# A change to a kernel

A Trainium2 kernel in raw Bass for eight cores. Each change is traced through the code before it is run; then its result is given, and at the end why.

## The inputs

From the reference program:

~~~python
D_MODEL = 1024
BATCH = 8
SEQ = 2048
DEPTH = 1
DEC_BATCH = 128
DEC_SEQ = 8
PAST_LEN = 16384
PAGE_SIZE = 128
D_CONV = D_MODEL
CONV_WIDTH = 3
POOL_WINDOWS = (2, 4, 8, 16)
N_POOL_GROUPS = len(POOL_WINDOWS)
D_POOL = D_MODEL
POOL_GROUP = D_POOL // N_POOL_GROUPS
POOL_BUF = max(POOL_WINDOWS) - 1
D_FF = 4 * D_MODEL
D_IN_ALL = 3 * D_CONV + D_POOL + 2 * D_MODEL
EPS = 1e-6
kernel_name = "gated_conv_pool_hybrid_step"
def setup_inputs(seed: int = 0) -> dict:
    key = jax.random.key(seed)
    ks = jax.random.split(key, 16)
    n = jax.random.normal
    f32 = jnp.float32
    return {
        "x_prompt": n(ks[0], (BATCH, SEQ, D_MODEL), f32),
        "x_sample": n(ks[1], (DEC_BATCH, DEC_SEQ, D_MODEL), f32),
        "state_conv": n(ks[2], (DEPTH, DEC_BATCH, CONV_WIDTH - 1, D_CONV), f32),
        "state_pool": n(ks[3], (DEPTH, DEC_BATCH, POOL_BUF, D_POOL), f32),
        "g_pre_mix": 1.0 + 0.05 * n(ks[4], (DEPTH, D_MODEL), f32),
        "w_in": n(ks[5], (DEPTH, D_MODEL, D_IN_ALL), f32) * D_MODEL ** -0.5,
        "b_gate": 0.1 * n(ks[6], (DEPTH, 2 * D_MODEL), f32),
        "w_conv": n(ks[7], (DEPTH, CONV_WIDTH, D_CONV), f32) * CONV_WIDTH ** -0.5,
        "w_out_conv": n(ks[8], (DEPTH, D_CONV, D_MODEL), f32) * D_CONV ** -0.5,
        "w_pool_group": n(ks[9], (DEPTH, N_POOL_GROUPS, POOL_GROUP, POOL_GROUP), f32) * POOL_GROUP ** -0.5,
        "pool_scale": 1.0 + 0.05 * n(ks[10], (DEPTH, D_POOL), f32),
        "w_o": n(ks[11], (DEPTH, D_MODEL, D_MODEL), f32) * D_MODEL ** -0.5,
        "g_post_mix": 1.0 + 0.05 * n(ks[12], (DEPTH, D_MODEL), f32),
        "g_pre_mlp": 1.0 + 0.05 * n(ks[13], (DEPTH, D_MODEL), f32),
        "w_up": n(ks[14], (DEPTH, D_MODEL, D_FF), f32) * D_MODEL ** -0.5,
        "w_down": n(ks[15], (DEPTH, D_FF, D_MODEL), f32) * D_FF ** -0.5,
        "g_post_mlp": 1.0 + 0.05 * n(jax.random.fold_in(key, 99), (DEPTH, D_MODEL), f32),
    }
~~~

## The kernel

This version passes the check below. Parts that the changes do not touch are left out, as marked.

~~~python
import numpy as np
from contextlib import ExitStack
import concourse.bass as bass
import concourse.mybir as mybir
from concourse.bass_utils import run_bass_kernel_spmd
F32 = mybir.dt.float32
BF16 = mybir.dt.bfloat16
ALU = mybir.AluOpType
AF = mybir.ActivationFunctionType
SZ = {F32: 4, BF16: 2}
D = 1024
KC = 8
EPS = 1e-6
NCORES = 8
POOL_W = (2, 4, 8, 16)
NP = 2048
NT = 17
TGS = [(0, 512, "p"), (512, 512, "p"), (1024, 512, "p"), (1536, 512, "p"), (2048, 128, "s")]
HTG = [(0, 1), (2, 3, 4)]
HBASE = [0, 1024]
XN_POOL = frozenset(range(1, 8))
NSTAT = 63
O_H = 0
O_A = 34816
O_PL = O_A + 18432
O_T = O_PL + 9216
O_SPT = O_T + 24832
O_M = O_SPT + 7680
O_S = O_M + 18432
AR_BYTES = 210112
NCH = 33
O_W = 138432
LOW = 8
O_WPG = O_W + NCH * 2048
SLOT = {}
for _j in range(8):
    for _c in range(3):
        SLOT[("a", 0, _j, _c)] = 8 + 3 * _j + _c
for _j, _s in enumerate((17, 20, 23, 26, 29, 16, 19, 22)):
# ... lines 40 to 45 left out
def half_of(tg):
    return 0 if tg < 2 else 1
def conv_no(j, tg):
    return 2 * j + tg if tg < 2 else 16 + 3 * j + (tg - 2)
def mix_no(m, tg):
    return 2 * m + tg if tg < 2 else 16 + 3 * m + (tg - 2)
def tile_group(i):
    return i // 4
def program_order():
    s = []
    def weights(*keys):
        for key in keys:
            s.append(("w", key))
    def sums_up(half, b):
        s.append(("ws", half, b))
    s.append(("setup",))
    for i in range(4):
        s.append(("xload", i))
    weights(*[("a", 0, 0, c) for c in range(3)], ("a", 0, 1, 0), ("a", 0, 1, 1))
    s.append(("warm", 22))
    s.append(("xnorm", 0))
    s.append(("xnorm", 1))
    weights(("a", 0, 1, 2), ("a", 0, 2, 0))
    s.append(("xtr", 0))
    s.append(("xnorm", 2))
    weights(("a", 0, 2, 1), ("a", 0, 2, 2))
    for i in range(4, 8):
        s.append(("xload", i))
    s.append(("xtr", 1))
    s.append(("xnorm", 3))
    s.append(("xtr", 2))
    s.append(("cbanks", ((0, 0),)))
    for lo, c in ((0, 0), (128, 0), (256, 0), (0, 1)):
        s.append(("cmm", 0, 0, lo, lo + 128, (c,)))
    s.append(("xtr", 3))
    s.append(("cmm", 0, 0, 128, 256, (1,)))
    s.append(("cmm", 0, 0, 256, 384, (1,)))
    for q in range(4):
        s.append(("cmm", 0, 0, 128 * q, 128 * q + 128, (2,) if q < 3 else (0, 1, 2)))
    s.append(("cew", 0, 0))
    s.append(("cbanks", ((1, 0),)))
    s.append(("cmm", 1, 0, 0, 512, (0, 1, 2)))
    s.append(("xnorm", 4))
    s.append(("cew", 1, 0))
    s.append(("xnorm", 5))
    weights(*[("a", 0, 3, c) for c in range(3)])
    for i in range(8, 11):
        s.append(("xload", i))
    s.append(("cbanks", ((2, 0),)))
    s.append(("cmm", 2, 0, 0, 512, (0, 1, 2)))
    s.append(("xtr", 4))
    s.append(("xtr", 5))
    s.append(("xnorm", 6))
    s.append(("cew", 2, 0))
    s.append(("xnorm", 7))
    weights(*[("a", 0, j, c) for j in range(4, 8) for c in range(3)])
    s.append(("wpg",))
    s.append(("cbanks", ((0, 1), (1, 1))))
    for q in range(4):
        for j in range(2):
            s.append(("cmm", j, 1, 128 * q, 128 * q + 128, (0, 1, 2)))
        if q < 2:
            s.append(("xtr", 6 + q))
    s.append(("cew", 0, 1))
    s.append(("cew", 1, 1))
    def conv(j, tg):
        s.append(("cbanks", ((j, tg),)))
        s.append(("cmm", j, tg, 0, TGS[tg][1], (0, 1, 2)))
        s.append(("cew", j, tg))
    weights(("u", 0, 0), ("m", 0, 0))
    conv(2, 1)
    ahead = {0: [("u", 0, 1)], 2: [("m", 0, 1)], 4: [("m", 0, 2), ("u", 0, 2)], 6: [("m", 0, 3)], 8: [("m", 0, 4)]}
    for n, (j, tg) in enumerate((j, tg) for j in range(3, 8) for tg in (0, 1)):
        weights(*ahead.get(n, ()))
        if n < 9:
            s.append(("xnorm", 8 + n))
            if 11 + n < NT:
                s.append(("xload", 11 + n))
        conv(j, tg)
        if n > 0:
            s.append(("xtr", 7 + n))
        if n == 1:
            s.append(("late_setup",))
    weights(("u", 0, 3))
    s.append(("b0_loads",))
    for i in range(3):
        s.append(("xr", i))
    for j in range(2):
        for tg in HTG[0]:
# ... lines 135 to 138 left out
        for tg in HTG[0]:
# ... lines 140 to 146 left out
        for tg in HTG[1]:
# ... lines 148 to 156 left out
        for tg in HTG[1]:
# ... lines 158 to 163 left out
        for tg in HTG[1]:
# ... lines 165 to 246 left out
        for key in ((1, 3), (3, 0), (3, 1), (3, 2), (3, 3)) if half == 1 else ():
# ... lines 248 to 264 left out
class Banks:
    def __init__(self):
        self.now = 0
        self.rest = [0] * 8
        self.held = set()
        self.freed = [()] * 8
        self.of = {}
        self.wait = {}
    def touch(self, b):
        self.now += 1
        self.rest[b] = self.now
    def take(self, key, after, hold=False):
        b = min((i for i in range(8) if i not in self.held), key=lambda i: self.rest[i])
        self.give(key, b, after)
        if hold:
            self.held.add(b)
    def take_pair(self, key, after):
        b = min(range(0, 8, 2), key=lambda i: max(self.rest[i], self.rest[i + 1]))
        self.give(key, b, after)
        self.give(key + (1,), b + 1, after)
    def give(self, key, b, after):
        self.touch(b)
        self.of[key], self.wait[key] = b, self.freed[b]
        self.freed[b] = after
    def end(self, *keys):
        for key in keys:
            self.held.discard(self.of[key])
            self.touch(self.of[key])
def plan_banks(order):
    B = Banks()
    for u in order:
        kind, a = u[0], u[1:]
        if kind == "warm":
            B.take(("warm",), ())
        elif kind == "xtr":
            B.take(("xtr", a[0]), (("evT", a[0]),))
            B.end(("xtr", a[0]))
        elif kind == "cbanks":
            for j, tg in a[0]:
                for c, end in enumerate(("xv", "z", "Ap")):
                    B.take(("conv", j, tg, c), ((end, conv_no(j, tg)),))
        elif kind == "cew":
            B.end(*[("conv", a[0], a[1], c) for c in (0, 1, 2)])
        elif kind == "u":
            B.take(("u",) + a, (("uc",) + a,))
            B.end(("u",) + a)
        elif kind == "m":
            for c, end in enumerate(("sig", "sig", "mA", "mB")):
                B.take(("m",) + a + (c,), ((end, mix_no(*a), c) if c < 2 else (end, mix_no(*a)),))
            B.end(*[("m",) + a + (c,) for c in range(4)])
        elif kind == "mixout":
            B.take_pair(("o", a[0]), (("mixn", a[0]),))
        elif kind == "first":
            B.end(("o", a[0]), ("o", a[0], 1))
        elif kind == "new":
            half, b, part = a
            for e in range(2):
                n = 2 * b + e
                if part == 1:
# ... lines 324 to 368 left out
def prod(xs):
    r = 1
    for x in xs:
        r *= int(x)
    return r
class Events:
    def __init__(self, nc, stack, known):
        self.nc, self.stack, self.known = nc, stack, known
        self.sems, self.count, self.value = {}, {}, {}
    def sem(self, name):
        if name not in self.sems:
            self.sems[name] = self.stack.enter_context(self.nc.semaphore(name))
        return self.sems[name]
    def up(self, name, by, event):
        self.count[name] = self.count.get(name, 0) + by
        self.value[event] = (name, self.count[name])
        return self.sem(name), by
    def tick(self, engine, *event):
        return self.up(engine + "_done", 1, event)
    def land(self, buffer, *event):
        return self.up("dma_" + buffer, 16, event)
    def at(self, *event):
        name, value = self.known[event] if self.known is not None else ("pe_done", 1)
        return self.sem(name), value
class Waiter:
    def __init__(self, eng):
        self.eng = eng
        self.seen = {}
    def wait_ge(self, sem, value):
        if self.seen.get(sem.name, 0) < value:
            self.seen[sem.name] = value
            self.eng.wait_ge(sem, value)
def view(t, boff, dt, shape):
    n = prod(shape)
    e0 = boff // 2
    ap = t[:, e0:e0 + n * SZ[dt] // 2]
    if dt != BF16:
        ap = ap.bitcast(dt)
    if len(shape) == 2:
        ap = ap.rearrange("p (a b) -> p a b", b=shape[1])
    elif len(shape) == 3:
        ap = ap.rearrange("p (a b c) -> p a b c", b=shape[1], c=shape[2])
    return ap
def write_program(nc, known):
    def din(name, shape):
        return nc.dram_tensor(name, list(shape), F32, kind="ExternalInput").ap()
    def dout(name, shape):
        return nc.dram_tensor(name, list(shape), F32, kind="ExternalOutput").ap()
# ... lines 417 to 438 left out
    x1_d = nc.dram_tensor("x1_d", [NT, 128, D], F32, kind="Internal").ap()
    def x_rows(i):
        return x_p[i * 128:(i + 1) * 128, :] if i < 16 else x_s[:, :]
    def y_rows(i):
        return y_p[i * 128:(i + 1) * 128, :] if i < 16 else y_s[:, :]
    def to_all(v):
        return bass.AP(v.tensor, 0, [[0, 128], [1, D]])
    stack = ExitStack()
    with stack:
        sb = lambda name, shape, dt: stack.enter_context(nc.sbuf_tensor(name, shape, dt))
        AR = sb("AR", [128, AR_BYTES // 2], BF16)
        IDB = sb("IDB", [128, 128], BF16)
        CS = sb("CS", [128, 72], F32)
        STAT = sb("STAT", [128, 64], F32)
        ZO = sb("ZO", [128, KC, 2], F32)
        UO = sb("UO", [128, KC, 15], F32)
        SCT = sb("SCT", [128, KC, 32], F32)
        FAC = sb("FAC", [128, 5, 16], F32)
        PS = stack.enter_context(nc.psum_tensor("PS", [128, 8, 512], F32))
        EV = Events(nc, stack, known)
        at, tick, land = EV.at, EV.tick, EV.land
        ORDER = program_order()
        BANK = plan_banks(ORDER)
        def arv(off, dt, shape):
            return view(AR, off, dt, shape)
        HH = [arv(O_H, BF16, [KC, 1024]), arv(O_H + 16384, BF16, [KC, 1152])]
        WPG = arv(O_WPG, BF16, [4, 2, 256])
        def hk(k, a, b):
            h = 0 if a < 1024 else 1
            return HH[h][:, k, a - HBASE[h]:b - HBASE[h]]
        def h_tile(i):
            h = 0 if i < 8 else 1
            l = i * 128 - HBASE[h]
            return HH[h][:, :, l:l + 128]
# ... lines 473 to 475 left out
        C_BG, C_WC, C_PS, C_GM, C_EPS = 0, 16, 40, 48, 64
        def cs(col, n=1):
            return CS[:, col:col + n]
        stat_col = {}
        def stat(*key):
            if key not in stat_col:
                stat_col[key] = len(stat_col) % NSTAT
            return STAT[:, stat_col[key]:stat_col[key] + 1]
# ... lines 484 to 499 left out
        def bank(*key):
            return PS[:, BANK.of[key], :]
        def pair(*key):
            return bass.AP(PS, BANK.of[key] * 512, [[4096, 128], [1, D]])
        XS = [arv(O_M + i * 4096, F32, [D]) for i in range(11)]
        Z = [arv(O_T + i * 4112, F32, [1028]) for i in range(2)]
        ZX = arv(O_SPT, F32, [1028])
        ZSX = [arv(O_T + 8224 + i * 640, F32, [16, 10]) for i in range(2)]
        XV = [arv(O_T + 9504 + i * 2048, F32, [512]) for i in range(2)]
        TCV = [arv(O_T + 13600 + i * 2048, F32, [512]) for i in range(2)]
        XN = [arv(O_T + 17696 + i * 2048, BF16, [D]) for i in range(3)]
        UC = [arv(O_T + i * 2112, F32, [527]) for i in range(3)]
        S1 = [arv(O_T + 6336 + i * 2048, F32, [512]) for i in range(2)]
        S2 = [arv(O_T + 10432 + i * 2048, F32, [512]) for i in range(2)]
        USX = [arv(O_T + 14528 + i * 1472, F32, [16, 23]) for i in range(2)]
        TMPC = arv(O_T + 17472, F32, [16])
        PB = arv(O_T + 17536, F32, [527])
        QB = arv(O_T + 19648, F32, [527])
        PSX = arv(O_T + 21760, F32, [16, 23])
        QSX = arv(O_T + 23232, F32, [16, 23])
        SPT = arv(O_SPT, F32, [KC, 240])
        IDF = arv(O_T + 9504, F32, [128])
        o = O_S + 5376
        GPM = arv(o + 16384, F32, [D])
        GPL = arv(o + 20480, F32, [D])
        XR = [[o + i * 4096 for i in range(3)],
              [143360, 147456, 76992, 81088, 85184, 55296, 38912, 47104, 63488]]
        MT = [[o + 12288, O_S], [68800, O_S]]
        HN = [[o + 24576 + i * 2048 for i in range(5)], [89280, 91328, 72896, 74944]]
        def xr(i):
            return arv(XR[0][i % 3] if i < 8 else XR[1][i - 8], F32, [D])
        def mt(i, dt):
            return arv(MT[i // 8 if i < 16 else 1][i % 2], dt, [D])
        def hn_slot(i):
            return i % 5 if i < 8 else i % 4
        def hn(i):
            return arv(HN[0 if i < 8 else 1][hn_slot(i)], BF16, [D])
        def conv_w(h, j, c):
            off = SLOT[("a", 0, j, c)] if h == 0 else SLOT[("a", 1, j)] + c
            return arv(O_W + off * 2048, BF16, [KC, 128])
        def w_chunk(key, c):
            return arv(O_W + (SLOT[key] + c) * 2048, BF16, [KC, 128])
        def w_out(nh):
            return arv(O_W + SLOT[("o", nh)] * 2048, BF16, [KC, 512])
        def w_rows(key):
            if key[0] == "a":
                return (w_a[key[2]][:, key[3]:key[3] + 1, :], 1) if key[1] == 0 else (w_a[key[2]], 3)
            if key[0] == "u":
                return w_u[key[2]], 2
            if key[0] == "m":
                return w_m[key[2]], 3
            return w_o[key[1]], 4
        W0, W1, W2, W3 = (144576 + i * 16384 for i in range(4))
        O_Y = 100352
        LAY = [
# ... lines 555 to 565 left out
        GPO = arv(0, F32, [D])
        XL = (4096, 8192, 12288, 43008, 47104, 75776, 79872, 38912,
              8192, 43008, 47104, 75776, 79872, 34816, 38912, 67584, 4096)
        SMT = arv(12288, F32, [D])
        SA = arv(133120, BF16, [32, 128])
        JUNK = arv(141312, BF16, [D])
        HF = [slice(0, 512), slice(512, 1024)]
        def act_at(u, q, n=1):
            return arv(O_A + (u // 8) * 32768 + q * 8192 + (u % 8) * 1024, BF16, [n * 512])
        def hq(half, q):
            return HH[half][:, 4 * (q // 2):4 * (q // 2) + 4, (q % 2) * 512:(q % 2) * 512 + 512]
        def ts_at(half, i):
            return arv(LAY[half]["ts"] + i * 4096, BF16, [4, 512])
        def up_raw(half, b, i):
            L = LAY[half]
            return arv(L["raw"][b % 3] + i * 2048 if i < 3 else L["a22"][b % 4], BF16, [8, 128])
        def up_sum(half, b, i):
            L = LAY[half]
            if i == 1:
                return up_raw(half, b, 2) if L["s1"] is None else arv(L["s1"][b % 2], BF16, [8, 128])
            return arv(L["ws"][b % 2][i - 2], BF16, [8, 128])
        def ubuf(half, kind, n):
            base, turns = {"p": (0, 2), "q": (2, 3), "c": (5, 2), "t": (7, 2)}[kind]
            return arv(LAY[half]["u"][base + n % turns], F32, [512])
        def bq(half, q, u, n=1):
            return arv(LAY[half]["b"][q] + u * 1024, BF16, [n * 512])
        def y_at(u, n=1):
            return arv(O_Y + u * 1024, BF16, [n * 512])
        def xl_at(i):
            return arv(XL[i], F32, [D])
        def t1v(half, i, side=None):
            off = LAY[half]["t1"][i]
            return arv(off, F32, [D]) if side is None else arv(off + side * 2048, F32, [512])
        def cr2v(half, i):
            return arv(LAY[half]["cr2"][i], F32, [512])
        def cl2v(half, i):
            return arv(LAY[half]["cl2"][i], F32, [512])
        def z_buffer(j, tg):
            return ZX if (half_of(tg), j) == (0, 2) else Z[j % 2]
        u_prompt = [u[1:] for u in ORDER if u[0] == "u" and TGS[u[2]][2] == "p"]
        u_place = {ju: n for n, ju in enumerate(u_prompt)}
        def uc_buffer(j, tg):
            return UC[u_place[j, tg] % 3]
        def tensor_program(e):
            w = Waiter(e)
            def bank_free(*key):
                for event in BANK.wait[key]:
                    w.wait_ge(*at(*event))
            def conv_products(j, tg, lo, hi, blocks):
                h, c0 = half_of(tg), TGS[tg][0]
                for i in range((c0 + lo) // 128, (c0 + hi + 127) // 128):
                    w.wait_ge(*at("evT", i))
                for c in blocks:
# ... lines 619 to 622 left out
                    for k in range(KC):
                        mm = e.matmul(bank("conv", j, tg, c)[:, lo:hi], wt[:, k, :], hk(k, c0 + lo, c0 + hi),
                                      start=(k == 0), stop=(k == KC - 1))
                    mm.then_inc(*tick("pe", "conv", conv_no(j, tg), c))
            def pool_product(j, tg):
                h, (c0, n, kind) = half_of(tg), TGS[tg]
                bank_free("u", j, tg)
                w.wait_ge(*at("w", ("u", h, j // 2)))
                wt = w_chunk(("u", h, j // 2), j % 2)
                for k in range(KC):
                    mm = e.matmul(bank("u", j, tg)[:, 0:n], wt[:, k, :], hk(k, c0, c0 + n),
                                  start=(k == 0), stop=(k == KC - 1))
                mm.then_inc(*tick("pe", "u", j, tg))
            def mix_products(m, tg):
# ... lines 637 to 646 left out
                bank_free("m", m, tg, 2)
                w.wait_ge(*at("Ap", conv_no(7, tg)))
                for k in range(KC):
                    mm = e.matmul(bank("m", m, tg, 2)[:, 0:n], w_chunk(("m", h, m), 0)[:, k, :],
# ... lines 651 to 659 left out
            def out_product(i):
                l = i * 128 - HBASE[0 if i < 8 else 1]
                w.wait_ge(*at("merge", mix_no(7, tile_group(i))))
                for nh in range(2):
                    bank_free(*(("o", i) + ((1,) if nh else ())))
                    w.wait_ge(*at("w", ("o", nh)))
                    for k in range(KC):
                        mm = e.matmul(PS[:, BANK.of["o", i] + nh, :], mgT[:, k, l:l + 128], w_out(nh)[:, k, :],
                                      start=(k == 0), stop=(k == KC - 1))
                    mm.then_inc(*tick("pe", "mix", i, nh))
            def up_product(b, wt, src, first):
                for k in range(4):
                    mm = e.matmul(PS[:, b, :], wt[:, k, :], src[:, k, :], start=(first and k == 0), stop=(k == 3),
                                  skip_group_check=True)
                return mm
# ... lines 675 to 721 left out
            def up_sample(b):
                bank_free("s", b)
                w.wait_ge(*at("up1", 1, b))
                w.wait_ge(*at("turned", 16))
                for fi in range(4):
                    f, second = fi // 2, fi % 2
                    for k in range(KC):
                        wt = up_raw(1, b, 2 * second + k // 4)
                        mm = e.matmul(bank("s", b)[:, fi * 128:(fi + 1) * 128], wt[:, 4 * f + k % 4, :],
                                      hk(k, 2048, 2176), start=(fi == 0 and k == 0), stop=(k == KC - 1),
                                      skip_group_check=True)
                mm.then_inc(*tick("pe", "Ms", b))
            def down(to, lhs, i, half, q, us, first, end):
                for n in us:
                    mm = e.matmul(PS[:, to, :], lhs(n)[:, i * 128:(i + 1) * 128], bq(half, q, n),
                                  start=(first and n == us[0]), stop=(end and n == us[-1]), skip_group_check=True)
                return mm
            def down_sample(to, odd, q, pc, first, end):
                for n in range(4 * pc, 4 * pc + 4):
                    mm = e.matmul(PS[:, to, :], SA[:, 2 * n + odd, :], bq(1, q, n), start=(first and n == 0),
                                  stop=(end and n == 15))
                return mm
            def acts(q):
                return lambda n: act_at(n, q)
# ... lines 746 to 821 left out
            def down_6(half):
                for pc in range(4):
                    w.wait_ge(*at("b0b", half, pc))
                    w.wait_ge(*at("a0", half, 1))
                    for i in range(4):
                        if pc == 0:
                            w.wait_ge(*at("P1", half, i))
                        mm = down(BANK.of["db", half, i], acts(0), i, half, 0, range(4 * pc, 4 * pc + 4), False, pc == 3)
                        if pc == 3:
                            mm.then_inc(*tick("pe", "D6", half, i))
            def down_7(half):
                w.wait_ge(*at("b1", half, 3))
                w.wait_ge(*at("a2", half, 1))
                for i in range(4):
                    w.wait_ge(*at("C12", half, i))
                    mm = down(BANK.of["db", half, i], acts(2), i, half, 1, range(16), False, True)
                    mm.then_inc(*tick("pe", "D7", half, i))
            def down_4(half):
                w.wait_ge(*at("b2", half, 3))
                w.wait_ge(*at("rq3", half, 15))
                for i in range(4):
                    w.wait_ge(*at("C22", half, i))
                    mm = down(BANK.of["db", half, i], acts(3), i, half, 2, range(16), False, True)
                    mm.then_inc(*tick("pe", "D4", half, i))
# ... lines 846 to 889 left out
        def scalar_program(e):
            w = Waiter(e)
            def square_sum(junk, x, ss, *event):
                e.activation(junk, x, AF.Square, accum_out=ss).then_inc(*tick("act", "sq", *event))
                w.wait_ge(*at("sq", *event))
                e.activation(ss, ss, AF.Sqrt, bias=cs(C_EPS), scale=1.0 / D).then_inc(*tick("act", "root", *event))
            def conv(j, tg):
                h, (c0, n, kind), no = half_of(tg), TGS[tg], conv_no(j, tg)
                l0 = c0 - HBASE[h]
                xv, tcv = XV[no % 2], TCV[no % 2]
                if kind == "p":
                    zb = z_buffer(j, tg)
                    taps, x_v, x_b, t_v = zb[:, l0:l0 + n], xv[:, 0:n], bank("conv", j, tg, 0)[:, 0:n], tcv[:, 0:n]
                    if tg == 2:
                        w.wait_ge(*at("cv2", conv_no(j - 2, 3) if j > 1 else conv_no(7, 1)))
                        e.activation(zb[:, 0:2], ZO[:, j, :], AF.Identity).then_inc(*tick("act", "z_edge", j, tg))
                else:
                    zb = ZSX[j % 2]
                    sw = lambda ap: ap[:, 0:n].rearrange("p (s t) -> p s t", t=8)
                    taps, x_v, x_b, t_v = zb[:, :, 0:8], sw(xv), sw(bank("conv", j, tg, 0)), sw(tcv)
                    if j == 0:
                        w.wait_ge(*at("stc"))
                    if j > 1:
                        w.wait_ge(*at("cv2", conv_no(j - 2, 4)))
                    e.activation(zb[:, :, 0:2], SCT[:, j, :].rearrange("p (s t) -> p s t", t=2),
                                 AF.Identity).then_inc(*tick("act", "z_edge", j, tg))
                if tg == 2 and j == 0:
                    w.wait_ge(*at("merge", mix_no(7, 1)))
                if no > 1:
                    w.wait_ge(*at("z", no - 2))
                w.wait_ge(*at("conv", no, 0))
                e.activation(x_v, x_b, AF.Identity).then_inc(*tick("act", "xv", no))
                w.wait_ge(*at("const"))
                if no > 1:
                    w.wait_ge(*at("Ap", no - 2))
                if tg in (2, 4):
                    w.wait_ge(*at("z_edge", j, tg))
                w.wait_ge(*at("z", no))
                e.activation(t_v, taps, AF.Identity, scale=cs(C_WC + j)).then_inc(*tick("act", "cv0", no))
                if kind == "s":
                    e.activation(SCT[:, j, :].rearrange("p (s t) -> p s t", t=2), zb[:, :, 8:10],
                                 AF.Identity).then_inc(*tick("act", "z_last", j, tg))
                elif tg in (1, 3):
                    e.activation(ZO[:, j, :], zb[:, 1024:1026], AF.Identity).then_inc(*tick("act", "z_last", j, tg))
            def pool(j, tg):
                n, kind = TGS[tg][1:]
                if kind == "p":
# ... lines 937 to 960 left out
            def gates(m, tg):
                n, q = TGS[tg][1], mix_no(m, tg)
                if q > 1:
                    w.wait_ge(*at("merge", q - 2))
                for b, s in ((0, S1), (1, S2)):
                    w.wait_ge(*at("gate", q, b))
                    e.activation(s[q % 2][:, 0:n], bank("m", m, tg, b)[:, 0:n], AF.Sigmoid,
                                 bias=cs(C_BG + 8 * b + m)).then_inc(*tick("act", "sig", q, b))
# ... lines 969 to 991 left out
            def up_c11(half, b):
                for f in range(2):
                    n = 2 * b + f
                    if n > 1:
                        w.wait_ge(*at("rq0", half, n - 2))
                    w.wait_ge(*at("M2", half, n))
                    e.activation(ubuf(half, "p", n), bank("a", half, n),
                                 AF.Relu).then_inc(*tick("act", "c11", half, n))
            def up_c21(half, b):
                for f in range(2):
                    n = 2 * b + f
                    if half == 1 and f == 0:
                        w.wait_ge(*at("sqs", b))
                    if n > 1:
                        w.wait_ge(*at("rq1", half, n - 2))
                    w.wait_ge(*at("M4", half, n))
                    e.activation(ubuf(half, "t", n), bank("b", half, n),
                                 AF.Relu).then_inc(*tick("act", "c21", half, n))
# ... lines 1010 to 1026 left out
            for u in ORDER:
# ... lines 1028 to 1104 left out
                elif kind == "d5":
                    half = a[0]
                    for i in range(4):
# ... lines 1108 to 1113 left out
                        e.activation(JUNK[:, HF[0]], cr2v(half, i), AF.Square,
                                     accum_out=stat("r", half, i)).then_inc(*tick("act", "sq_r", half, i))
                elif kind == "d6":
                    half = a[0]
# ... lines 1118 to 1129 left out
        def vector_program(e):
            w = Waiter(e)
            def reciprocal(ss, root, *event):
                w.wait_ge(*at(root, *event))
                e.reciprocal(ss, ss).then_inc(*tick("dve", "rstd", *event))
                w.wait_ge(*at("rstd", *event))
            def conv(j, tg):
                h, (c0, n, kind), no = half_of(tg), TGS[tg], conv_no(j, tg)
                l0 = c0 - HBASE[h]
                xv, tcv = XV[no % 2], TCV[no % 2]
                if kind == "p":
                    zb, nn = z_buffer(j, tg), n
                    z = lambda a, b: zb[:, l0 + a:l0 + b]
                    flat = lambda ap: ap[:, 0:n]
                    out = ApT[:, j, l0:l0 + n]
                    if j > 1 and (j, h) != (2, 0):
                        w.wait_ge(*at("z_last", j - 2, 1 if h == 0 else 3))
                        w.wait_ge(*at("cv0", conv_no(j - 2, 1 if h == 0 else 3)))
                    elif h == 1:
                        w.wait_ge(*at("z_last", 7, 1))
                else:
                    zb, nn = ZSX[j % 2], 8
                    z = lambda a, b: zb[:, :, a:b]
                    flat = lambda ap: ap[:, 0:n].rearrange("p (s t) -> p s t", t=8)
                    out = flat(ApT[:, j, l0:l0 + n])
                    if j > 1:
                        w.wait_ge(*at("z_last", j - 2, tg))
                w.wait_ge(*at("conv", no, 1))
                w.wait_ge(*at("xv", no))
                e.tensor_tensor(z(2, 2 + nn), flat(bank("conv", j, tg, 1)), flat(xv),
                                ALU.mult).then_inc(*tick("dve", "z", no))
                w.wait_ge(*at("const"))
                w.wait_ge(*at("z", no))
                w.wait_ge(*at("cv0", no))
                e.scalar_tensor_tensor(flat(tcv), z(1, 1 + nn), cs(C_WC + 8 + j), flat(tcv), ALU.mult,
                                       ALU.add).then_inc(*tick("dve", "cv1", no))
                w.wait_ge(*at("cv1", no))
                e.scalar_tensor_tensor(flat(tcv), z(2, 2 + nn), cs(C_WC + 16 + j), flat(tcv), ALU.mult,
                                       ALU.add).then_inc(*tick("dve", "cv2", no))
                w.wait_ge(*at("conv", no, 2))
                w.wait_ge(*at("cv2", no))
                e.tensor_tensor(out, flat(bank("conv", j, tg, 2)), flat(tcv),
                                ALU.mult).then_inc(*tick("dve", "Ap", no))
            def pool(j, tg):
                h, (c0, n, kind), g, pj = half_of(tg), TGS[tg], j // 2, j % 4
                l0, win = c0 - HBASE[h], POOL_W[j // 2]
# ... lines 1176 to 1219 left out
                if tg == 0:
# ... lines 1221 to 1223 left out
                    else:
                        nf = win - 1
                        w.wait_ge(*at("late"))
                        e.tensor_tensor(TMPC[:, 0:nf], total[:, 15:15 + nf], FAC[:, g, 0:nf],
                                        ALU.mult).then_inc(*tick("dve", "first_sums", j))
                        w.wait_ge(*at("first_sums", j))
                        e.scalar_tensor_tensor(plT[:, pj, 0:nf], uc[:, 15:15 + nf], -float(win), TMPC[:, 0:nf],
                                               ALU.mult, ALU.add).then_inc(*tick("dve", "pooled", j, tg))
            def merge(m, tg):
                h, (c0, n, kind), q = half_of(tg), TGS[tg], mix_no(m, tg)
# ... lines 1234 to 1236 left out
                w.wait_ge(*at("sig", q, 0))
                e.tensor_tensor(s1, bank("m", m, tg, 2)[:, 0:n], s1, ALU.mult).then_inc(*tick("dve", "mA", q))
                w.wait_ge(*at("late"))
                w.wait_ge(*at("Bp", q))
                w.wait_ge(*at("sig", q, 1))
                e.scalar_tensor_tensor(s2, bank("m", m, tg, 3)[:, 0:n], cs(C_PS + m), s2, ALU.mult,
                                       ALU.mult).then_inc(*tick("dve", "mB", q))
                w.wait_ge(*at("mB", q))
                e.tensor_tensor(mgT[:, m, l0:l0 + n], s1, s2, ALU.add).then_inc(*tick("dve", "merge", q))
# ... lines 1246 to 1285 left out
            def relu_square(x, n, half, q):
                e.scalar_tensor_tensor(act_at(n, q), x, 0.0, x, ALU.max, ALU.mult).then_inc(
                    *tick("dve", "rq" + str(q), half, n))
            def act_sum(name, half, out, a, b, op):
# ... lines 1290 to 1304 left out
            def acts(q):
                return lambda n, count: act_at(n, q, count)
            def down_sum(name, half, out, a, b, after, pc):
                for event in after:
                    w.wait_ge(*at(*event))
                e.tensor_tensor(bq(half, out, 4 * pc, 4), bq(half, a, 4 * pc, 4), bq(half, b, 4 * pc, 4),
                                ALU.subtract).then_inc(*tick("dve", name, half, pc))
            def sums_b0b(half):
                for pc in range(4):
                    down_sum("b0b", half, 0, 3, 0,
                             (("dn", half, 3, pc), ("D5", half, 3), ("b0", half, pc)), pc)
            def sums_b1(half):
                for pc in range(4):
                    after = (("dn", half, 3, pc),) if half == 0 else (("dn", 1, 3, pc), ("smp2", 3))
                    down_sum("b1", half, 1, 3, 1, after + (("b0", half, pc),), pc)
            def sums_b2(half):
                for pc in range(4):
                    down_sum("b2", half, 2, 2, 0, (("b0b", half, pc), ("D2", half, 3)), pc)
            def out_scale(x, t):
                ss = stat("y", t)
                reciprocal(ss, "root", "y", t)
                w.wait_ge(*at("gpo"))
                e.scalar_tensor_tensor(x, x, ss, GPO, ALU.mult, ALU.mult).then_inc(*tick("dve", "mlpn", t))
            for u in ORDER:
                kind, a = u[0], u[1:]
                if kind == "setup":
                    e.memset(cs(C_EPS), EPS).then_inc(*tick("dve", "eps"))
                    w.wait_ge(*at("ident"))
                    e.tensor_copy(IDB[:, :], IDF).then_inc(*tick("dve", "idb"))
                    for z in Z + [ZX]:
                        e.memset(z[:, 0:2], 0.0).then_inc(*tick("dve", "z_zero"))
                elif kind == "xnorm":
                    i = a[0]
                    ss = stat("x", i)
                    reciprocal(ss, "root", "x", i)
                    if i not in XN_POOL:
                        e.tensor_scalar(XN[i % 3], XS[i % 11], ss, None, ALU.mult).then_inc(*tick("dve", "xn", i))
                elif kind == "xtr":
                    i = a[0]
                    w.wait_ge(*at("tr", i))
                    w.wait_ge(*at("const"))
                    scale = bass.AP(CS, C_GM, [[72, 128], [1, KC], [0, 128]])
                    e.tensor_tensor(h_tile(i), bank("xtr", i).bitcast(BF16).rearrange("p (k t) -> p k t", t=128),
                                    scale, ALU.mult).then_inc(*tick("dve", "evT", i))
                elif kind == "cew":
                    conv(*a)
                elif kind == "late_setup":
                    w.wait_ge(*at("iota"))
                    for g, win in enumerate(POOL_W):
                        e.tensor_scalar(FAC[:, g, :], FAC[:, 4, :], float(win), None, ALU.min).then_inc(
                            *tick("dve", "late"))
                        w.wait_ge(*at("const"))
                        e.tensor_scalar(cs(C_PS + 2 * g, 2), cs(C_PS + 2 * g, 2), 1.0 / win, None, ALU.mult).then_inc(
                            *tick("dve", "fac_min", g))
                        w.wait_ge(*at("fac_min", g))
                        e.reciprocal(FAC[:, g, :], FAC[:, g, :]).then_inc(*tick("dve", "fac_rec", g))
                        w.wait_ge(*at("fac_rec", g))
                        e.tensor_scalar(FAC[:, g, :], FAC[:, g, :], float(win), None, ALU.mult).then_inc(
                            *tick("dve", "late"))
                elif kind == "u":
# ... lines 1365 to 1367 left out
                elif kind == "first":
# ... lines 1369 to 1371 left out
                    e.scalar_tensor_tensor(mt(i, F32), pair("o", i), stat("mix", i), GPM, ALU.mult,
                                           ALU.mult).then_inc(*tick("dve", "mixn", i))
                    if i > 7:
                        w.wait_ge(*at("xr", i))
                        w.wait_ge(*at("mixn", i))
                        e.tensor_tensor(xr(i), mt(i, F32), xr(i), ALU.add).then_inc(*tick("dve", "x1", i))
                elif kind == "second":
# ... lines 1379 to 1381 left out
                    e.scalar_tensor_tensor(hn(i), xr(i), stat("x1", i), GPL, ALU.mult,
                                           ALU.mult).then_inc(*tick("dve", "hn", i))
                elif kind == "hsum":
                    token_sums(*a)
                elif kind == "ws":
                    weight_sums(*a)
                elif kind == "fin" and a[2] == 2:
                    half, b, part = a
                    for n in (2 * b, 2 * b + 1):
# ... lines 1391 to 1398 left out
                        w.wait_ge(*at("c11", half, n))
                        e.tensor_tensor(act_at(n, 0), x, x, ALU.mult).then_inc(*tick("dve", "rq0", half, n))
                elif kind == "old" and a[2] in (6, 7):
                    half, b, part = a
# ... lines 1403 to 1462 left out
                elif kind == "d5":
                    half = a[0]
                    for i in range(4):
# ... lines 1466 to 1470 left out
                        w.wait_ge(*at("sq_r", half, i))
                        e.tensor_scalar(s0, s0, 1.0 / D, EPS, ALU.mult, ALU.add).then_inc(*tick("dve", "s0e", half, i))
                        w.wait_ge(*at("C22", half, i))
                        e.tensor_tensor(x, x, GPO[:, HF[1]], ALU.mult).then_inc(*tick("dve", "gp1", half, i))
                elif kind == "d6":
                    half = a[0]
                    for i in range(4):
                        t, s1 = 8 * half + 4 + i, stat("l", half, i)
                        w.wait_ge(*at("D4", half, i))
                        w.wait_ge(*at("sq_l", half, i))
                        e.tensor_tensor(cl2v(half, i), bank("db", half, i), GPO[:, HF[0]],
                                        ALU.mult).then_inc(*tick("dve", "gp0", half, i))
                        w.wait_ge(*at("root_l", half, i))
                        e.reciprocal(s1, s1).then_inc(*tick("dve", "rstd_l", half, i))
                        w.wait_ge(*at("rstd_l", half, i))
                        w.wait_ge(*at("xl", t))
                        for side, x in ((0, cl2v(half, i)), (1, cr2v(half, i))):
                            e.scalar_tensor_tensor(x, x, s1, xl_at(t)[:, HF[side]], ALU.mult,
                                                   ALU.add).then_inc(*tick("dve", "yl", t, side))
        def gpsimd_program(e):
            w = Waiter(e)
            def load_block(key):
                rows, n = w_rows(key)
                if key == ("a", 0, 0, 0):
                    w.wait_ge(*at("x", 0))
                elif key == ("a", 0, 3, 0):
                    w.wait_ge(*at("x", 5))
                elif key == ("u", 0, 0):
                    w.wait_ge(*at("conv", conv_no(0, 1), 2))
                elif key == ("m", 0, 0):
                    w.wait_ge(*at("conv", conv_no(1, 1), 1))
                elif key == ("u", 0, 1):
                    w.wait_ge(*at("conv", conv_no(2, 1), 0))
                elif key == ("m", 0, 1):
                    w.wait_ge(*at("conv", conv_no(3, 1), 0))
                elif key in (("m", 0, 2), ("u", 0, 2)):
                    w.wait_ge(*at("conv", conv_no(4, 1), 2))
                elif key in (("m", 0, 3), ("m", 0, 4)):
                    w.wait_ge(*at("conv", conv_no(5 if key[2] == 3 else 6, 1), 2))
                elif key == ("u", 0, 3):
                    w.wait_ge(*at("conv", conv_no(7, 1), 1))
                elif key == ("m", 0, 5):
                    w.wait_ge(*at("Bp", mix_no(0, 1)))
# ... lines 1514 to 1534 left out
                elif key == ("a", 1, 5):
                    w.wait_ge(*at("conv", conv_no(0, 4), 2))
                elif key in (("a", 1, 6), ("a", 1, 7)):
                    w.wait_ge(*at("conv", conv_no(key[2] - 5, 4), 2))
                elif key == ("u", 1, 0):
                    w.wait_ge(*at("conv", conv_no(3, 4), 2))
                elif key in (("m", 1, 0), ("u", 1, 1)):
                    w.wait_ge(*at("conv", conv_no(4, 4), 2))
                elif key in (("m", 1, 1), ("m", 1, 2)):
                    w.wait_ge(*at("conv", conv_no(4 + key[2], 4), 2))
                elif key == ("u", 1, 2):
                    w.wait_ge(*at("conv", conv_no(7, 4), 2))
                elif key == ("m", 1, 3):
                    w.wait_ge(*at("u", 1, 4))
# ... lines 1549 to 1619 left out
                    *land("dn%d_%d" % (q, pc), "dn", half, q, pc))
            def out_add(x, t):
                w.wait_ge(*at("xl", t))
                w.wait_ge(*at("mlpn", t))
                e.tensor_tensor(x, x, xl_at(t), ALU.add).then_inc(*tick("pool", "y", t))
            for u in ORDER:
                kind, a = u[0], u[1:]
                if kind == "setup":
                    e.memset(IDF, 0.0).then_inc(*tick("pool", "idf"))
                    w.wait_ge(*at("idf"))
                    e.affine_select(out=IDF, in_=IDF, compare_op=ALU.not_equal, fill=1.0, base=0,
                                    pattern=[[-1, 128]], channel_multiplier=1).then_inc(*tick("pool", "ident"))
                    e.iota(FAC[:, 4, :], pattern=[[1, 16]], base=1, channel_multiplier=0,
                           allow_small_or_imprecise_dtypes=True).then_inc(*tick("pool", "iota"))
                elif kind == "w":
                    load_block(a[0])
                elif kind == "wpg":
                    e.dma_start(out=WPG[:, :, :, :], in_=w_pg).then_inc(*land("wpg", "wpg"))
                elif kind == "xnorm" and a[0] in XN_POOL:
                    i = a[0]
                    w.wait_ge(*at("rstd", "x", i))
                    e.tensor_scalar(XN[i % 3], XS[i % 11], stat("x", i), None, ALU.mult).then_inc(
                        *tick("pool", "xn", i))
                elif kind == "first" and a[0] < 8:
                    i = a[0]
                    w.wait_ge(*at("xr", i))
                    w.wait_ge(*at("mixn", i))
                    e.tensor_tensor(xr(i), mt(i, F32), xr(i), ALU.add).then_inc(*tick("pool", "x1", i))
                elif kind == "upload":
                    load_up(*a)
                elif kind == "dnload":
                    load_down(*a)
                elif kind == "fin" and a[2] == 4:
                    half, b, part = a
                    for n in (2 * b, 2 * b + 1):
                        t = ubuf(half, "t", n)
                        if (half, n) == (0, 4):
                            w.wait_ge(*at("x1_out", 15))
                        elif (half, n) == (0, 9):
                            w.wait_ge(*at("x1_out", 10))
                        elif (half, n) == (0, 13):
                            w.wait_ge(*at("x1_out", 11))
                        w.wait_ge(*at("c21", half, n))
                        e.tensor_tensor(act_at(n, 1), t, t, ALU.mult).then_inc(*tick("pool", "rq1", half, n))
                elif kind == "upsmp":
                    b = a[0]
# ... lines 1666 to 1668 left out
                    w.wait_ge(*at("relu_s", b))
                    e.tensor_tensor(SA[:, 4 * b:4 * b + 4, :], t, t, ALU.mult).then_inc(*tick("pool", "sqs", b))
                elif kind == "d3" and a[0] == 1:
                    out_add(SMT, 16)
# ... lines 1673 to 1675 left out
        def sync_program(e):
            w = Waiter(e)
            def load_x1(*tiles):
                for t in tiles:
                    w.wait_ge(*at("x1_out", t))
# ... lines 1681 to 1695 left out
            def load_xr(i):
                if i < 3:
                    w.wait_ge(*at("xn", 16))
                elif i < 8:
                    w.wait_ge(*at("x1_out", i - 3))
# ... lines 1701 to 1715 left out
            for u in ORDER:
                kind, a = u[0], u[1:]
                if kind == "xload":
# ... lines 1719 to 1723 left out
                    elif i > 10:
                        w.wait_ge(*at("xn", i - 11))
                    e.dma_start(out=XS[i % 11], in_=x_rows(i)).then_inc(*land("x%d" % (i % 11), "x", i))
                elif kind == "late_setup":
                    e.dma_start(out=SCT[:, :, :], in_=st_conv).then_inc(*land("stc", "stc"))
                elif kind == "b0_loads":
                    w.wait_ge(*at("cv2", conv_no(2, 1)))
                    w.wait_ge(*at("z_last", 2, 1))
                    e.dma_start(out=SPT[:, :, :], in_=st_pool).then_inc(*land("stp", "stp"))
                    w.wait_ge(*at("xn", 10))
                    e.dma_start(out=GPM, in_=to_all(g_post_mix)).then_inc(*land("gpm", "gpm"))
                    e.dma_start(out=GPL, in_=to_all(g_pre_mlp)).then_inc(*land("gpl", "gpl"))
# ... lines 1736 to 1796 left out
def build_program():
    counts = write_program(bass.Bass("TRN2", target_bir_lowering=False), None)
    nc = bass.Bass("TRN2", target_bir_lowering=False)
    write_program(nc, counts)
    return nc
_NC_CACHE = {}
def kernel(**inputs):
# ... lines 1804 to 1842 left out
    R = res.results
# ... lines 1844 to 1852 left out
~~~

## The check

Each version is built for the chip and then run in the instruction-level simulator with its race detector on. The run must end, and the outputs must be finite and agree with the reference within bounds. A version can fail by a data race, a semaphore race, a deadlock, NaN or inf, wrong values, a read of memory that it has not written, or a refusal by the build. The simulator fills memory that was never written with NaN and refuses most reads of bytes that still belong to an earlier tile. The race detector takes semaphore waits and drains, with what follows from them, as order. Queue order serves between TensorE's matmuls and transposes, except in the row-tile case below; on another engine it does not order a compute instruction's write after an earlier compute instruction's read, whatever the distance. It also counts as data races, when nothing orders them, two engines on one PSUM bank and 32-partition quadrant, reads included; two matmuls from different row tiles of one tiling mode into one bank and quadrant; and two Pool instructions in which different Q7 cores both read or both write the same 16 partitions, the cores being counted from each operand's start partition. A wait on an engine's compute instruction covers its earlier compute instructions. Most reads of SBUF or PSUM bytes last written under another tensor's name are refused, padding included.

## Change 1, to the kernel above

~~~diff
--- before.py
+++ after.py
@@ -18,7 +18,6 @@
 TGS = [(0, 512, "p"), (512, 512, "p"), (1024, 512, "p"), (1536, 512, "p"), (2048, 128, "s")]
 HTG = [(0, 1), (2, 3, 4)]
 HBASE = [0, 1024]
-XN_POOL = frozenset(range(1, 8))
 NSTAT = 63
 O_H = 0
 O_A = 34816
@@ -61,57 +60,61 @@
     s.append(("setup",))
     for i in range(4):
         s.append(("xload", i))
-    weights(*[("a", 0, 0, c) for c in range(3)], ("a", 0, 1, 0), ("a", 0, 1, 1))
+    weights(*[("a", 0, j, c) for j in range(3) for c in range(3)])
     s.append(("warm", 22))
-    s.append(("xnorm", 0))
-    s.append(("xnorm", 1))
-    weights(("a", 0, 1, 2), ("a", 0, 2, 0))
-    s.append(("xtr", 0))
-    s.append(("xnorm", 2))
-    weights(("a", 0, 2, 1), ("a", 0, 2, 2))
     for i in range(4, 8):
         s.append(("xload", i))
+    def tiles(c, *which):
+        for q in which:
+            s.append(("cmm", 0, 0, 128 * q, 128 * q + 128, (c,)))
+    s.append(("xnorm", 0))
+    s.append(("xtr", 0))
+    s.append(("xnorm", 1))
     s.append(("xtr", 1))
+    s.append(("cbanks", ((0, 0),)))
+    tiles(0, 0)
+    s.append(("xnorm", 2))
+    s.append(("xtr", 2))
+    tiles(0, 1)
+    tiles(1, 0)
     s.append(("xnorm", 3))
-    s.append(("xtr", 2))
-    s.append(("cbanks", ((0, 0),)))
-    for lo, c in ((0, 0), (128, 0), (256, 0), (0, 1)):
-        s.append(("cmm", 0, 0, lo, lo + 128, (c,)))
     s.append(("xtr", 3))
-    s.append(("cmm", 0, 0, 128, 256, (1,)))
-    s.append(("cmm", 0, 0, 256, 384, (1,)))
-    for q in range(4):
-        s.append(("cmm", 0, 0, 128 * q, 128 * q + 128, (2,) if q < 3 else (0, 1, 2)))
+    tiles(0, 2)
+    tiles(1, 1, 2)
+    tiles(2, 0, 1, 2)
+    s.append(("cmm", 0, 0, 384, 512, (0, 1, 2)))
     s.append(("cew", 0, 0))
     s.append(("cbanks", ((1, 0),)))
     s.append(("cmm", 1, 0, 0, 512, (0, 1, 2)))
     s.append(("xnorm", 4))
     s.append(("cew", 1, 0))
-    s.append(("xnorm", 5))
     weights(*[("a", 0, 3, c) for c in range(3)])
     for i in range(8, 11):
         s.append(("xload", i))
-    s.append(("cbanks", ((2, 0),)))
-    s.append(("cmm", 2, 0, 0, 512, (0, 1, 2)))
+    s.append(("cbanks", ((2, 0), (0, 1))))
+    s.append(("cmm", 2, 0, 0, 512, (0,)))
     s.append(("xtr", 4))
+    s.append(("cmm", 0, 1, 0, 128, (0, 1, 2)))
+    s.append(("xnorm", 5))
+    s.append(("cmm", 2, 0, 0, 512, (1,)))
     s.append(("xtr", 5))
+    s.append(("cmm", 0, 1, 128, 256, (0, 1, 2)))
     s.append(("xnorm", 6))
+    s.append(("cmm", 2, 0, 0, 512, (2,)))
+    s.append(("xtr", 6))
     s.append(("cew", 2, 0))
-    s.append(("xnorm", 7))
+    s.append(("cmm", 0, 1, 256, 384, (0, 1, 2)))
     weights(*[("a", 0, j, c) for j in range(4, 8) for c in range(3)])
     s.append(("wpg",))
-    s.append(("cbanks", ((0, 1), (1, 1))))
-    for q in range(4):
-        for j in range(2):
-            s.append(("cmm", j, 1, 128 * q, 128 * q + 128, (0, 1, 2)))
-        if q < 2:
-            s.append(("xtr", 6 + q))
+    s.append(("xnorm", 7))
+    s.append(("xtr", 7))
+    s.append(("cmm", 0, 1, 384, 512, (0, 1, 2)))
     s.append(("cew", 0, 1))
-    s.append(("cew", 1, 1))
     def conv(j, tg):
         s.append(("cbanks", ((j, tg),)))
         s.append(("cmm", j, tg, 0, TGS[tg][1], (0, 1, 2)))
         s.append(("cew", j, tg))
+    conv(1, 1)
     weights(("u", 0, 0), ("m", 0, 0))
     conv(2, 1)
     ahead = {0: [("u", 0, 1)], 2: [("m", 0, 1)], 4: [("m", 0, 2), ("u", 0, 2)], 6: [("m", 0, 3)], 8: [("m", 0, 4)]}
@@ -302,7 +305,7 @@
         elif kind == "cbanks":
             for j, tg in a[0]:
                 for c, end in enumerate(("xv", "z", "Ap")):
-                    B.take(("conv", j, tg, c), ((end, conv_no(j, tg)),))
+                    B.take(("conv", j, tg, c), ((end, conv_no(j, tg)),), hold=True)
         elif kind == "cew":
             B.end(*[("conv", a[0], a[1], c) for c in (0, 1, 2)])
         elif kind == "u":
@@ -1337,8 +1340,7 @@
                     i = a[0]
                     ss = stat("x", i)
                     reciprocal(ss, "root", "x", i)
-                    if i not in XN_POOL:
-                        e.tensor_scalar(XN[i % 3], XS[i % 11], ss, None, ALU.mult).then_inc(*tick("dve", "xn", i))
+                    e.tensor_scalar(XN[i % 3], XS[i % 11], ss, None, ALU.mult).then_inc(*tick("dve", "xn", i))
                 elif kind == "xtr":
                     i = a[0]
                     w.wait_ge(*at("tr", i))
@@ -1491,8 +1493,8 @@
             w = Waiter(e)
             def load_block(key):
                 rows, n = w_rows(key)
-                if key == ("a", 0, 0, 0):
-                    w.wait_ge(*at("x", 0))
+                if key in (("a", 0, 0, 1), ("a", 0, 0, 2)):
+                    w.wait_ge(*at("x", key[3] - 1))
                 elif key == ("a", 0, 3, 0):
                     w.wait_ge(*at("x", 5))
                 elif key == ("u", 0, 0):
@@ -1635,11 +1637,6 @@
                     load_block(a[0])
                 elif kind == "wpg":
                     e.dma_start(out=WPG[:, :, :, :], in_=w_pg).then_inc(*land("wpg", "wpg"))
-                elif kind == "xnorm" and a[0] in XN_POOL:
-                    i = a[0]
-                    w.wait_ge(*at("rstd", "x", i))
-                    e.tensor_scalar(XN[i % 3], XS[i % 11], stat("x", i), None, ALU.mult).then_inc(
-                        *tick("pool", "xn", i))
                 elif kind == "first" and a[0] < 8:
                     i = a[0]
                     w.wait_ge(*at("xr", i))
~~~

### Trace

1. The diff, hunk by hunk.
 - Constant `XN_POOL` is removed.
 - `program_order`: the nine weight blocks for j 0..2 are queued together, xloads 4..7 move up, and xnorm/xtr pairs 0..7 are re-interleaved with `cmm` units. (2,0) and (0,1) now open together, and (1,1) becomes a plain `conv(1, 1)`.
 - `plan_banks`: `cbanks` takes with `hold=True`.
 - `vector_program`: DVE writes every `XN[i % 3]` and ticks every `xn`.
 - `load_block`: blocks (0,0,1) and (0,0,2) wait on x 0 and x 1; (0,0,0) waits on nothing.
 - `gpsimd_program`: the Pool `xn` branch and its `rstd` wait go.

2. Names. The printed uses of `XN_POOL` were the definition, the DVE test and the Pool branch, and all three are deleted. `at("xn", i)` resolves by event name, so tiles 1..7 now resolve to `dve_done` instead of `pool_done`. `write_program` runs twice and the second run uses fresh counts, so no value is stale.

3. Banks, run by hand. `take` picks the unheld bank with the smallest `rest`.
 - warm takes 0, xtr 0 takes 1, xtr 1 takes 2, conv (0,0) takes 3, 4, 5 (held), xtr 2 takes 6, xtr 3 takes 7.
 - `cew` (0,0) releases 3, 4, 5. (1,0) takes 0, 1, 2, which `cew` (1,0) releases.
 - The rest order is now 6, 7, 3, 4, 5, 0, 1, 2. So (2,0) gets 6, 7, 3 and (0,1) gets 4, 5, 0, which makes six held.
 - xtr 4 takes 1, xtr 5 takes 2, xtr 6 takes 1.
 - `cew` (2,0) releases 6, 7, 3. xtr 7 takes 2, the least recently touched. `cew` (0,1) releases the rest.
 In this opening there are always at least two free banks, so `min` never sees an empty set there. Without the hold, xtr 6 would still take 1; the hold makes it certain.

4. Can an open conv bank be given away or never released? Every `cbanks` entry printed has its `cew`, and `end` discards the key from `held`. `take_pair` ignores `held`, but in the printed early order no `mixout` falls between a `cbanks` and its `cew`. The later order is partly left out.

5. Bank waits. xtr 4 in bank 1 waits `z` of (1,0). xtr 5 in bank 2 waits `Ap` of (1,0). xtr 6 waits evT 4 and xtr 7 waits evT 5. (2,0) waits evT 2, evT 3 and `xv` of (0,0). (0,1) waits `z` and `Ap` of (0,0) and `xv` of (1,0). Each of those is an earlier unit in the order, so no wait points forward. The lines in `conv_products` that apply `bank_free` and the weight wait are left out. The first product in each conv bank starts at column 0 in every case, as it did before.

6. Do partial products damage one another? Each `cmm` closes its eight-k group before the next group begins, and groups of one bank use disjoint columns. The Trainium skill's PSUM page says a first matmul clears the bank's written bits but not its data. A finished 128-column group therefore survives the start of the next one; only an open group would be harmed, and none is left open.

7. Conv events. `up` overwrites `value[event]`, so ("conv",0,c) and ("conv",1,c) name the last group, columns 384 to 512, while (2,0) has one group per c. The tile coverage for (0,0): c0 gets 0, 1, 2; c1 gets 0, 1, 2; c2 gets 0, 1, 2; then 3 for all. For (0,1) the quarters 0..3 all get c 0, 1, 2. No column is missed or doubled, so ACT and DVE read complete banks, and only after PE has finished writing them.

8. Deadlock walk, opening. DVE runs xnorm 0, evT 0, xnorm 1, evT 1, xnorm 2, evT 2, xnorm 3, evT 3, `cew` (0,0). PE runs xtr 0, xtr 1, tile 0 of c0, xtr 2, tile 1 of c0, tile 0 of c1, xtr 3. evT 0 needs tr 0, which needs xn 0, already issued on DVE. ACT runs its roots in the same order. There is no cycle.

9. Deadlock walk, middle. DVE runs xnorm 4, `cew` (1,0), evT 4, xnorm 5, evT 5, xnorm 6, evT 6, `cew` (2,0), xnorm 7, evT 7, `cew` (0,1). PE runs (1,0), (2,0) c0, xtr 4, (0,1) tile 0, (2,0) c1, xtr 5, tile 1, (2,0) c2, xtr 6, tile 2, xtr 7, tile 3. `cew` (2,0) needs c0..c2, which PE issues before xtr 6. Tile 2 needs evT 6, ahead of `cew` (2,0) on DVE. xn 7 needs root 7, behind ACT's conv (2,0), which needs only z 4 and earlier products. The chain goes forward throughout.

10. XN reuse, now with DVE writing every `xn`. DVE has already done `w.wait_ge(*at("tr", i))` for i=0 in evT 0. For i=6 the wait is tr 3, met in evT 3; for i=8 it is tr 5, met in evT 5. The wait precedes the write in every case, and tr i-3 itself follows xn i-3, so the older write is ordered too. ACT's square output buffer is on a left-out line; with xtr i-3 ahead of xnorm i in all trips, any wait of that kind stays satisfiable.

11. XS reuse. xload 11 and later wait `xn` i-11. xn follows `rstd`, which follows root, which follows ACT's square, so both readers are covered. For tiles 6 and 7 the bytes are next filled by `load_xr` loads, whose first wait is xn 16, a later DVE instruction that covers the earlier DVE reads. The scalar operand `ss` is read after `wait_ge(*at("rstd", ...))`; this matters because the Trainium skill's VectorE page says the drain does not protect such a read. fp32 SBUF to bf16 SBUF is the form tile 0 already had.

12. XV, TCV and Z. The `cew` order is no 0, 2, 4, 1, 3, 5, unchanged. conv 2 and 4 share XV[0] and wait z 0 and z 2; TCV waits Ap 0 and Ap 2. conv 1 is the first user of XV[1].

13. Weight loads. (0,0,0) goes to slot 8 at byte 154816; XS[10] ends at 140032, so starting it early hits nothing. The x 1 wait could in principle be met by xload 12, but that load waits xn 1, which itself needs xload 1 landed, so only xload 1 can bring `dma_x1` to 16.

14. Slot reuse after conv. ("u",0,0) waits ("conv",1,2), the last use of j=0's blocks. ("m",0,0) waits ("conv",3,1), which now comes after all c0 and c1 products of (1,1). PE finishes in order, so j=0's third block and j=1's first two are free by then. Pool's lost `rstd` waits guarded nothing else among the printed loads; some load conditions are left out.

15. Weighing. No fault was found. The riskiest new access is DVE's rewrite of `XN[i % 3]` for tiles 3..7 under PE's transpose reads, closed by the `tr` wait in evT i-3 earlier on DVE. Next is the six-bank opening, closed by `hold=True` and the `BANK.wait` events. What remains open is left-out lines in `sync_program` and ACT's xnorm. The forecast is a pass.

Verdict before the run: it passes the check (chance of passing: 86 in 100).

### Result

The version passed the check. It also gave the right result on a Trainium2 chip.

## Why change 1 passed

A near version deadlocked:

~~~text
DeadlockException: Deadlock detected!
simulate(): machine quiescent with 5 timeline(s) still parked — deadlock:
  Core 0: PE waits for ACT, ACT waits for PE.
  Core 0: PE is stuck at I-360 (EventSemaphore, just before kernel.py:862): act_done (Sem109) is 23 and must be >= 24. ACT I-5873 (Activation, kernel.py:924) would add 1, but comes 1 instruction after I-5872, where ACT is stuck; 650 more instructions would add to it.
  Core 0: ACT is stuck at I-5872 (EventSemaphore, just before kernel.py:924): pe_done (Sem101) is 34 and must be >= 36. PE I-369 (Matmult, kernel.py:862) would add 1, but comes 9 instructions after I-360, where PE is stuck; 664 more instructions would add to it.
[cut]
~~~

From that version to this one:

~~~diff
--- before.py
+++ after.py
@@ -306,5 +306,5 @@
             for j, tg in a[0]:
                 for c, end in enumerate(("xv", "z", "Ap")):
-                    B.take(("conv", j, tg, c), ((end, conv_no(j, tg)),))
+                    B.take(("conv", j, tg, c), ((end, conv_no(j, tg)),), hold=True)
         elif kind == "cew":
             B.end(*[("conv", a[0], a[1], c) for c in (0, 1, 2)])
~~~

The easiest place to break is `xtr 7`, issued while conv (0,1) still lacks columns 384 to 512. `take` picks the unheld bank with the smallest `rest`, and of a conv's own units only `cew`, through `end`, touches its banks again.

Replaying `plan_banks` without `hold=True`: (2,0) gets banks 6, 7, 3 and (0,1) gets 4, 5, 0; `xtr 4` and `xtr 5` take 1 and 2. `xtr 6` then takes 6, which is harmless: its `xv` wait is for (2,0), whose block 0 is already multiplied. `cew` (2,0) touches 6, 7, 3, so `xtr 7` takes 4 and must wait for `xv` of (0,1).

ACT's `xv` waits for `at("conv", no, 0)`, the last quarter, which PE issues after `xtr 7`. Counting printed PE ticks, with one per transpose unit and none for the warm-up (inferred from left-out lines), gives 34 before `xtr 7`, 35 for it and 36 for that product. The message shows 34 with 36 needed. PE I-360 waits for ACT I-5873, which stands behind I-5872.

With `hold=True`, `xtr 6` takes 1 and `xtr 7` takes 2. The rule comes from the code and the message.

The trace in hindsight. The forecast was right, and step 3's held bank plan decided it. One statement there is false: "Without the hold, xtr 6 would still take 1". Bank 6 has `rest` 22 and bank 1 has 29, so `xtr 6` would take 6; `xtr 7` would then take 4, the open bank of (0,1), and deadlock. The trace thus had the protecting line and ranked the six-bank opening second, but missed what the line prevents. Its other printed banks and byte figures recount correctly. Steps 10, 14 and 15 left doubts on unseen lines of ACT's squares, `load_block` and `sync_program`; the pass settles these for the checker, and the chip run gave the right result.

To carry over. When an allocator picks the least recently touched PSUM bank and a change interleaves other takers with a conv group that is still open, replay the picks with and without the hold. Check that no taker's free-wait depends on a product that the same engine issues later.
